# A change to a kernel

A Trainium2 kernel in raw Bass. Each change is traced through the code before it is run; then its result is given, and at the end why.

## The inputs

From the reference program:

~~~python
D_MODEL = 1024
BATCH = 1
SEQ = 512
DEPTH = 1
HEAD_DIM = 64
N_HEADS = 8
N_KV_HEADS = 2
GROUP = N_HEADS // N_KV_HEADS
WINDOW = 128
BLOCK = 128
ATTN_SCALE = HEAD_DIM ** -0.5
ATTN_WIDTH = N_HEADS * HEAD_DIM
KV_WIDTH = N_KV_HEADS * HEAD_DIM
CONV_GROUPS = 8
CONV_WIDTH = CONV_GROUPS * 64
CONV_K = 3
IN_WIDTH = ATTN_WIDTH + 2 * KV_WIDTH + 3 * CONV_WIDTH + 2 * D_MODEL
D_FF = 2816
FFN_CONV_K = 3
NORM_EPS = 1e-5
DEPTH_2 = 2
CHUNK = 64
MIX_WIDTH = D_MODEL
ATT_HEADS = 8
ATT_HEAD_DIM = 64
ATT_WIDTH = ATT_HEADS * ATT_HEAD_DIM
LEFT_CHUNKS = 8
BAND = (LEFT_CHUNKS + 1) * CHUNK
REL_CLIP = 256
RET_HEADS = 4
RET_HEAD_DIM = 128
RET_WIDTH = RET_HEADS * RET_HEAD_DIM
SPLIT_WIDTHS = (ATT_WIDTH, ATT_WIDTH, ATT_WIDTH, ATT_WIDTH,
                RET_WIDTH, RET_WIDTH, RET_WIDTH, RET_WIDTH)
IN_WIDTH_2 = sum(SPLIT_WIDTHS)
EPS = 1e-6
ROPE_BASE = 10000.0
NEG_INF = -1e30
_drawn_inputs = setup_inputs
def setup_inputs(seed=0):
    out = dict(first_inputs(seed))
    for name, value in second_inputs(seed + 1).items():
        if name != "x":
            out[name + "_2"] = value
    return out
def setup_inputs(seed=0):
    import zlib
    import numpy as np
    out = dict(_drawn_inputs(seed))
    spreads = {}
    factors = {'sinks': 7.599, 'ffn_norm': 2.922, 'rel_bias_2': 8.0, 'final_gain_2': 2.867}
    for name, (base, spread) in spreads.items():
        noise = np.random.default_rng([zlib.crc32(name.encode()), seed]).standard_normal(out[name].shape)
        drawn = base * np.exp(spread * noise) if base else spread * noise
        out[name] = __import__('jax').numpy.asarray(drawn.astype(out[name].dtype))
    for name, factor in factors.items():
        out[name] = (out[name] * factor).astype(out[name].dtype)
    return out
~~~

## The kernel

This version passes the check below. Parts that the changes do not touch are left out, as marked.

~~~python
from contextlib import ExitStack
import numpy as np
import concourse.bass as bass
from concourse import mybir
F32 = mybir.dt.float32
F32R = mybir.dt.float32r
I32 = mybir.dt.int32
ALU = mybir.AluOpType
ACT = mybir.ActivationFunctionType
P = 128
SEQ = 512
NB = SEQ // P
D = 1024
KT = D // P
D_FF = 2816
FT = D_FF // P
BAND = 639
MASKED = -1e30
NO_MAX = -3e38
EPS1, EPS2 = 1e-5, 1e-6
RET_HEADS, RET_DIM = 4, 128
FF_PASSES = FT // 2
IN1, BRANCH, OUT1, UP, DOWN = 0, 34, 42, 50, 94
IN2, OUT2, LAYER_UNITS = 116, 148, 40
UNITS = IN2 + 2 * LAYER_UNITS
LAYERS = 2
IN1_TILES = [0, 1, 2, 3, 4, 5, 6, 7, 10, 11, 14, 15, 8, 9, 12, 13, 16, 17] + list(range(18, 34))
IN2_PANELS = [256 * i for i in list(range(6)) + list(range(8, 14)) + [6, 7, 14, 15]]
DOWN_ORDER = [0, 2, 1, 3, 4, 6, 5, 7]
ATT2 = 22
SPREAD_SLOTS = (9, 13, 17)
ATT1 = 20
C_MIX, C_BIN, C_FFN, C_FIN, C_GAIN, C_FGAIN, C_CONV = 0, 8, 42, 50, 58, 74, 82
N_COLS = 94
def emptied(u):
    return u + 1 if u < DOWN else u - IN2 + DOWN + 8 + 1
def shape_constants():
    c = np.arange(SEQ)[None, :]
    p = np.arange(P)[:, None]
    table = np.zeros((P, RET_HEADS * SEQ + 2), np.float32)
    for h in range(RET_HEADS):
        log_g = np.log1p(-(2.0 ** (-5.0 - h)))
        decay = np.exp(np.abs(c - p) * log_g) * RET_DIM ** -0.5
        decay[(p >= 64) & (c < 64)] = 0.0
        table[:, h * SEQ:(h + 1) * SEQ] = decay
    inv = 1.0 / (np.float32(10000.0) ** np.linspace(0.0, 1.0, 64, dtype=np.float32))
    table[:, RET_HEADS * SEQ] = np.concatenate([inv, inv]).astype(np.float32)
    table[:, RET_HEADS * SEQ + 1] = np.where(np.arange(P) < 64, -1.0, 1.0)
    return table
def two_pi_parts(scale):
    rest, parts = 2 * np.pi * scale, []
    for _ in range(5):
        unit = 2.0 ** (np.floor(np.log2(rest)) - 8)
        part = np.floor(rest / unit) * unit
        parts.append(float(part))
        rest -= part
    return parts
# ... lines 58 to 61 left out
):
    constants = nc.inline_tensor(shape_constants(), name="shape_constants")
    constants = constants if isinstance(constants, bass.AP) else constants.ap()
    band_rows = nc.dram_tensor("band_rows", (16, BAND + 1), F32, kind="Internal").ap()
    base = (nc.sbuf_base + 63) // 64 * 64
    K = 1024
    placed = [base]
    def keep(name, shape, dt):
        size = int(np.prod(shape[1:])) * 4
        t = nc.alloc_sbuf_tensor_at(name, shape, dt, offset=placed[0])
        placed[0] += (size + 31) // 32 * 32
        return t
    ident = keep("ident", [P, P], F32)
# ... lines 75 to 84 left out
    factor = keep("factor", [P, SEQ], F32)
# ... lines 86 to 105 left out
    def at(name, shape, dt, kb):
        size = int(np.prod(shape[1:])) * 4
        end = region + int(kb * K) + size
        assert end <= 229344, (name, end - 229344)
        return nc.alloc_sbuf_tensor_at(name, shape, dt, offset=region + int(kb * K))
# ... lines 111 to 153 left out
    straight = at("straight", [P, SEQ], F32, 76)
    swapped = at("swapped", [P, SEQ], F32, 78)
    gate2 = at("gate2", [P, 4, SEQ], F32, 80)
    decayed = at("decayed", [P, 2, SEQ], F32, 88)
    y_hi = at("y_hi", [P, KT, SEQ], F32R, 8)
    y_lo = at("y_lo", [P, KT, SEQ], F32R, 52)
    angle = at("angle", [P, SEQ], F32, 88)
    gained = at("gained", [P, 2, SEQ], F32, 88)
    turns_i = nc.alloc_sbuf_tensor_at("turns_i", [P, SEQ], I32, offset=squares_at)
    turns_f = nc.alloc_sbuf_tensor_at("turns_f", [P, SEQ], F32, offset=squares_at + 4 * SEQ)
    out_rows = at("out_rows", [P, NB, D], F32, 28)
    scaled = at("scaled", [P, 2, SEQ], F32, 44)
    main = [nc.alloc_psum_tensor(f"main{i}", [P, SEQ], F32) for i in range(4)]
    aux = [nc.alloc_psum_tensor(f"aux{i}", [P, SEQ], F32) for i in range(4)]
    def soft1(i, half, n):
        return (soft1_pair[:, i % 3, half, 0:n] if i % 3 < 2 else squares[:, 0, half * 256:half * 256 + n])
    def soft2(i, half, n):
        return soft2_pair[:, i % 3, half, 0:n] if i % 3 < 2 else squares[:, half, 0:n]
    def sem(name):
        return nc.alloc_semaphore(name)
    x_loaded = [sem(f"x_loaded{i}") for i in range(4)]
    mix_loaded = sem("mix_loaded")
    vec_loaded = sem("vec_loaded")
    raw_loaded = [sem("raw_loaded0"), sem("raw_loaded1")]
    bias_loaded = sem("bias_loaded")
    band_stored = sem("band_stored")
    rel_loaded = sem("rel_loaded")
    const_loaded = sem("const_loaded")
    out_stored = sem("out_stored")
    hi_ready = sem("hi_ready")
    lo_ready = sem("lo_ready")
    unit_done = sem("unit_done")
    bank_empty = sem("bank_empty")
    ident_ready = sem("ident_ready")
    vec_turned = sem("vec_turned")
    cols_ready = sem("cols_ready")
    x_turned = sem("x_turned")
# ... lines 191 to 215 left out
    probs_ready = sem("probs_ready")
    probs_turned = sem("probs_turned")
    turned_ready = sem("turned_ready")
    mixed = sem("mixed")
    mixed_read = sem("mixed_read")
# ... lines 221 to 260 left out
        def __init__(self, engine, semaphore):
            self.engine, self.semaphore, self.n = engine, semaphore, 0
            self.counts = {}
        def then(self, instruction):
            self.n += 1
            instruction.then_inc(self.semaphore, 1)
        def settle(self):
            self.engine.wait_ge(self.semaphore, self.counts.get(self.n, self.n))
        def enter_pass(self, passes_before, per_pass):
            self.first = self.n
            self.counts = {self.n + j: self.engine.snap(passes_before * per_pass + (self.n + j))
                           for j in range(1, per_pass + 1)}
        def leave_loop(self, passes):
            self.n, self.counts = self.first + passes * (self.n - self.first), {}
    def snapped(engine, values):
        return [v if isinstance(v, int) else engine.snap(v) for v in values]
    def pass_taps(j, i):
        return taps[:].rearrange("p (j g i c) -> p j g i c", j=3, g=2, c=2)[:, j, :, bass.ds(i, 1), :]\
            .rearrange("p j g i c -> p j g (i c)")
    def tile_rows(w, k0, kn, c0, cn):
        return w[k0 * P:(k0 + kn) * P, c0:c0 + cn].rearrange("(k p) c -> p k c", p=P)
    def first_slot(u):
        return 2 * (u - ATT1)
    def att_step(i):
        return i // NB, i % NB
# ... lines 286 to 288 left out
    def _(sp):
        def panel(n, first, second):
            if n >= 2:
                sp.wait_ge(lo_ready, 2 * n - 2)
            load(n % 2, first, second)
        def load(slot, first, second):
            sp.dma_start(raw[:, slot, 0:4, :], first).then_inc(raw_loaded[slot], 16)
            sp.dma_start(raw[:, slot, 4:8, :], second).then_inc(raw_loaded[slot], 16)
        def projection(n, w, c0):
            panel(n, tile_rows(w, 0, 4, c0, 256), tile_rows(w, 4, 4, c0, 256))
        def x_chunk(c):
            sp.dma_start(x_rows[:, :, 256 * c:256 * c + 256],
                         x[0, :, 256 * c:256 * c + 256].rearrange("(b p) d -> p b d", p=P))\
                .then_inc(x_loaded[c], 16)
# ... lines 303 to 360 left out
        for b in range(NB):
            sp.wait_ge(out_ready, b + 1)
            sp.dma_start(out[0, b * P:(b + 1) * P, :], out_rows[:, b, :]).then_inc(out_stored, 16)
        sp.wait_ge(out_stored, 16 * NB)
    @block.tensor
    def _(pe):
        def products(u, bank, rows, right_hi, right_lo, first, last, waits=None):
            for j, r in enumerate(rows):
                if waits:
                    waits(j)
                hi, lo = w_hi[:, u % 4, r, :], w_lo[:, u % 4, r, :]
                pe.matmul(bank, hi, right_hi[j], start=first and j == 0, stop=False)
                pe.matmul(bank, hi, right_lo[j], start=False, stop=False)
                done = pe.matmul(bank, lo, right_hi[j], start=False, stop=last and j == len(rows) - 1)
            return done
        def operands_wait(u):
            pe.wait_ge(lo_ready, u + 1)
            if u >= 4:
                pe.wait_ge(bank_empty, emptied(u - 4))
        def project(u, phase, order=tuple(range(KT)), middle=None, hi=x_hi, lo=x_lo, ready=x_ready,
                    wait=False):
            operands_wait(u)
            bank = main[u % 4][:]
            def tile_wait(j):
                if wait:
                    pe.wait_ge(ready, KT * phase + j + 1)
            for part in range(2):
                some = order[4 * part:4 * part + 4]
                done = products(u, bank, some, [hi[:, k, :] for k in some], [lo[:, k, :] for k in some],
                                part == 0, part == 1, lambda j, part=part: tile_wait(4 * part + j))
                if part == 0 and middle:
                    middle()
            done.then_inc(unit_done, 1)
        def sum_tokens(column, *squared):
            for b in range(NB):
                for j, tile in enumerate(squared):
                    done = pe.matmul(aux[3][:, column + b:column + b + 1], tile[:, b * P:(b + 1) * P],
                                     mean[:, 0:1], start=j == 0, stop=j == len(squared) - 1)
            return done
        def sum_norm(count, norms=1):
            pe.wait_ge(sq_added, count)
            if norms == 2:
                pe.wait_ge(final_added, KT)
            for which in range(norms):
                done = sum_tokens(NB * which, sum_sq[:, which, :])
            done.then_inc(norm_summed, 1)
        def spread_diagonal():
            pe.matmul(aux[3][:], ones[:], diag_hi[:].rearrange("p b s -> p (b s)"),
                      start=True, stop=False)
            return pe.matmul(aux[3][:], ones[:], diag_lo[:].rearrange("p b s -> p (b s)"),
                             start=False, stop=True)
        def spread_factor(index):
            pe.wait_ge(diagonal_ready, index + 1)
            if index == 3:
                pe.wait_ge(factor_ready, 3)
            spread_diagonal().then_inc(factor_spread, 1)
        def turn_v(source, index, bank):
            for b in range(NB):
                done = pe.transpose(bank[:, b * P:(b + 1) * P], source[:, b * P:(b + 1) * P], ident[:])
            done.then_inc(v_turned, 1)
        def mix(i, step, blocks, value, turned):
            pe.wait_ge(turned_ready, 2 * i + 2)
            if i >= 1:
                pe.wait_ge(mixed_read, i)
            for j, kb in enumerate(blocks):
                for half in range(2):
                    rows = slice(64 * half, 64 * half + 64)
                    done = pe.matmul(aux[3][rows, 0:P], value(kb, half),
                                     turned[:, half, j * P:(j + 1) * P],
                                     start=j == 0, stop=j == len(blocks) - 1)
            done.then_inc(mixed, 1)
        def turn(i, half, n, soft):
            pe.wait_ge(probs_ready, 2 * i + half + 1)
            if 2 * i + half >= 1:
                pe.wait_ge(turned_ready, 2 * i + half)
            for j in range(n):
                done = pe.transpose(aux[2][:, j * P:(j + 1) * P],
                                    soft(i, half, n * P)[:, j * P:(j + 1) * P], ident[:])
            done.then_inc(probs_turned, 1)
        def score(i, query, key, n):
            for half in range(2):
                if i >= 1:
                    pe.wait_ge(peaked, 2 * i - 1 + half)
                rows = slice(64 * half, 64 * half + 64)
                pe.matmul(aux[half][:, 0:n * P], query[rows], key[rows], start=True, stop=True)\
                    .then_inc(scored, 1)
        def attention_slot(s, first, blocks, query, key, value, soft, turned):
            if 3 <= s < 19:
                mix(first + s - 3, s - 3, blocks(s - 3), value(s - 3), turned)
            if 2 <= s < 18:
                turn(first + s - 2, 0, len(blocks(s - 2)), soft)
            if s < 16:
                score(first + s, query(s), key(s), len(blocks(s)))
            if 2 <= s < 18:
                turn(first + s - 2, 1, len(blocks(s - 2)), soft)
        pe.wait_ge(ident_ready, 1)
        pe.wait_ge(mix_loaded, 16)
        pe.transpose(aux[3][:, 0:KT], vec_rows[0:KT, :], ident[0:KT, 0:KT]).then_inc(vec_turned, 1)
        def turn_x(k):
            pe.wait_ge(x_loaded[k // 2], 16)
            if k == 3:
                pe.wait_ge(cols_ready, 1)
            if k >= 4:
                pe.wait_ge(h_ready, k - 3)
            for b in range(NB):
                done = pe.transpose(aux[k % 4][:, b * P:(b + 1) * P], x_rows[:, b, k * P:(k + 1) * P],
                                    ident[:])
            done.then_inc(x_turned, 1)
        turn_x(0)
        turn_x(1)
        for k in range(KT):
            if k + 2 < KT:
                turn_x(k + 2)
# ... lines 474 to 492 left out
        def slot1(s):
            attention_slot(s, 0, blocks1, query1, key1, value1, soft1, turned1)
# ... lines 495 to 525 left out
        with pe.Fori(1, FF_PASSES) as i:
            weights = snapped(pe, [4 * i + UP + part + 1 for part in range(4)])
            banks = snapped(pe, [4 * i + UP + part - 3 for part in range(4)])
            for part in range(4):
                u = UP + part
                pe.wait_ge(lo_ready, weights[part])
                pe.wait_ge(bank_empty, banks[part])
                products(u, main[u % 4][:], range(KT), [x_hi[:, k, :] for k in range(KT)],
                         [x_lo[:, k, :] for k in range(KT)], True, True).then_inc(unit_done, 1)
        for u in range(DOWN, IN2):
            panel, c = divmod(u - DOWN, 2)
            pe.wait_ge(lo_ready, u + 1)
            for j in (2 * panel, 2 * panel + 1):
                half, k = j // 11, 2 * (j % 11)
                if half == 1 and k == 0 and c == 0:
                    pe.wait_ge(bank_empty, emptied(DOWN - 1))
                pe.wait_ge(g_ready, k + 2)
                for ch in range(2):
# ... lines 544 to 552 left out
        for layer in range(LAYERS):
            u0 = IN2 + LAYER_UNITS * layer
            def slot2(s, layer=layer):
                attention_slot(s, 16 + 16 * layer, blocks2, query2, key2, value2, soft2, turned2)
            def ret_mix(r, layer=layer):
                n = 16 * layer + r
                head, j = divmod(r, NB)
                pe.wait_ge(ret_decayed, n + 1)
                if j == 0:
                    if n:
                        pe.wait_ge(ret_read, 4 * layer + head)
                    pe.wait_ge(v_ready, 1 + 8 * layer + 4 + head + 1)
                pe.matmul(aux[2][:, j * P:SEQ], rv[:, j, head * P:(head + 1) * P],
                          decayed[:, r % 2, 0:SEQ - j * P], start=j == 0, stop=j == NB - 1,
                          skip_group_check=True).then_inc(ret_mixed, 1)
# ... lines 568 to 588 left out
            for i in range(32):
                u = u0 + i
                def slot(s, i=i, layer=layer):
                    if s % 2 == 0 and 9 <= s // 2 <= 12 or s % 2 == 0 and 21 <= s // 2 <= 24:
                        t = s // 2 - 9 if s // 2 <= 12 else s // 2 - 21 + 4
                        pe.wait_ge(bank_empty, emptied(u0 + s // 2 - 1))
                        if t == 4:
                            pe.wait_ge(mixed_read, 16 * (layer + 2))
# ... lines 597 to 608 left out
                def middle(i=i, layer=layer):
                    slot(2 * i)
                    if i == 1 and layer == 1:
                        sum_norm(4 * KT)
                    if i == 2 and layer == 1:
                        spread_factor(4)
                    if i == 3 and layer == 0:
                        spread_factor(3)
# ... lines 617 to 623 left out
                def spread_last(layer=layer):
                    pe.wait_ge(ret_diagonal, 4 * layer + RET_HEADS)
                    spread_diagonal().then_inc(ret_spread, 1)
# ... lines 627 to 646 left out
    def _(act):
# ... lines 648 to 650 left out
        def preload(function):
            act.activation(unused[:], ident[:, 0:1], function)
        act.wait_ge(ident_ready, 1)
        preload(ACT.Copy)
        def split(u, loaded=None, done=None):
            if u >= UNITS:
                return
            n = u // 2
            act.wait_ge(raw_loaded[n % 2], 32 * (n // 2 + 1) if loaded is None else loaded)
            if u >= 4:
                act.wait_ge(unit_done, u - 3 if done is None else done)
            act.activation(w_hi[:, u % 4, :, :], raw[:, n % 2, :, (u % 2) * P:(u % 2 + 1) * P],
                           ACT.Copy).then_inc(hi_ready, 1)
        def input_tile(n, k, gain):
            act.activation(x_hi[:, k, :], h[:, k, :], ACT.Copy, scale=gain).then_inc(x_hi_ready, 1)
            square(n, k)
        def square(n, k, two=False):
            last_use = n if n % KT == 0 else n - 1
            if last_use >= 1:
                act.wait_ge(sq_added, last_use)
            if two:
                if n > 2 * KT + 1:
                    act.wait_ge(final_added, n - 2 * KT - 1)
                act.activation(gained[:, n % 2, :], h[:, k, :], ACT.Square,
                               scale=cols[:, C_FIN + k:C_FIN + k + 1])
            act.activation(squares[:, n % 2, :], h[:, k, :], ACT.Square)\
                .then_inc(sq_ready, 1)
        def norm_root(index, norms):
            act.wait_ge(norm_inverted, index + 1)
            act.activation(r_tok[:, 0:norms, :], r_tok[:, 0:norms, :], ACT.Sqrt).then_inc(root_ready, 1)
        def spread(index, target):
            act.wait_ge(factor_spread, index + 1)
            act.activation(target[:], aux[3][:], ACT.Copy).then_inc(factor_ready, 1)
        def exps(i, n, soft, sink=None):
            for half in range(2):
                act.wait_ge(peak_ready, 2 * i + half + 1)
                negative = neg_peak[:, i % 2, half:half + 1]
                if sink is not None:
                    head = sink + half
                    act.activation(sink_exp[:, i % 2, half:half + 1], sink_cols[:, head:head + 1],
                                   ACT.Exp, bias=negative)
                block = soft(i, half, n * P)
                act.activation(block, block, ACT.Exp, bias=negative,
                               accum_out=total[:, i % 2, half:half + 1]).then_inc(exp_ready, 1)
        def copy_turned(i, half, n, turned):
            act.wait_ge(probs_turned, 2 * i + half + 1)
            if i >= 1:
                act.wait_ge(mixed, i)
            act.activation(turned[:, half, 0:n * P], aux[2][:, 0:n * P], ACT.Copy)\
                .then_inc(turned_ready, 1)
        def attention_slot(s, first, blocks, soft, turned, sink):
            if 2 <= s < 18:
                copy_turned(first + s - 2, 0, blocks(s - 2), turned)
            if s < 16:
                exps(first + s, blocks(s), soft, sink(s))
            if 2 <= s < 18:
                copy_turned(first + s - 2, 1, blocks(s - 2), turned)
        act.wait_ge(cols_ready, 1)
        for k in range(KT):
            act.wait_ge(h_ready, k + 1)
            act.activation(x_hi[:, k, :], h[:, k, :], ACT.Copy, scale=cols[:, C_MIX + k:C_MIX + k + 1])\
                .then_inc(x_hi_ready, 1)
            if k == 0:
                split(0)
                split(1)
            square(k, k)
            if k in (4, 6):
                split(k // 2)
        act.wait_ge(cols_ready, 2)
        split(4)
        norm_root(0, 1)
        spread(0, factor)
        blocks1 = lambda s: min(s % NB + 1, 2)
        def slot1(s):
            attention_slot(s, 0, blocks1, soft1, turned1, lambda s: 2 * (s // NB))
        def attn_round(t):
            act.wait_ge(mixed_read, 4 * t + 4)
            act.activation(attn_hi[:, t, :], q1[:, t, :], ACT.Copy).then_inc(attn_hi_ready, 1)
        for u in range(IN1, BRANCH):
            tile = IN1_TILES[u]
# ... lines 731 to 737 left out
            if u < 6:
                act.wait_ge(bank_empty, u + 1)
                row = q1[:, u, :] if u < 4 else k_raw[:] if u == 4 else v_raw[:]
                if u == 4:
# ... lines 742 to 750 left out
            if u == 7:
                act.wait_ge(v_turned, 1)
                turned_v = aux[3][:].rearrange("p (b g d) -> p b g d", b=NB, g=2)
                act.activation(v_rows[:], turned_v, ACT.Copy).then_inc(v_ready, 1)
            if u in (10, 11, 16, 17):
                act.wait_ge(bank_empty, u + 1)
                act.activation(cx[:, u % 2, :], cx[:, u % 2, :], ACT.Identity, bias=bias)\
                    .then_inc(biased, 1)
            if u in (11, 12, 17, 18):
                t = (11, 12, 17, 18).index(u)
                act.wait_ge(conv_made, t + 1)
                act.activation(conv_hi[:, t, :], conv_f[:], ACT.Copy).then_inc(conv_hi_ready, 1)
            if u - ATT1 in (3, 5, 7, 9):
                attn_round((u - ATT1 - 3) // 2)
        def open_gates(m):
            act.wait_ge(bank_empty, 18 + 8 + m + 1)
            for g in range(2):
                tile = 8 * g + m
                done = act.activation(gates[:, tile, :], gates[:, tile, :], ACT.Sigmoid,
                                      bias=cols[:, C_BIN + 18 + tile:C_BIN + 19 + tile])
            done.then_inc(gate_ready, 1)
        open_gates(0)
        for u in range(BRANCH, OUT1):
# ... lines 774 to 778 left out
            act.wait_ge(merge_made, m + 1)
            act.activation(merged_hi[:, m, :], gates[:, m, :], ACT.Copy).then_inc(merged_hi_ready, 1)
        for u in range(OUT1, UP):
            m = u - OUT1
            act.wait_ge(unit_done, u + 1)
            split(u + 4)
            act.wait_ge(bank_empty, u + 1)
            input_tile(KT + m, m, cols[:, C_FFN + m:C_FFN + m + 1])
        norm_root(1, 1)
        def finish_gate(part, count):
            target = gate_y[:, part, :]
            act.wait_ge(up_made, count)
            act.activation(target, target, ACT.Silu).then_inc(silu_ready, 1)
        def finish_value(part, k, count):
            act.wait_ge(g_made, count)
            act.activation(g_hi[:, bass.ds(k, 1), :].rearrange("p k s -> p (k s)"), val_y[:, part, :],
                           ACT.Copy).then_inc(g_hi_ready, 1)
        def feed_forward(i, first):
            units = snapped(act, [4 * i + UP + j for j in range(5)])
            panels = snapped(act, [32 * i + 32 * ((UP + 4 + 2 * j) // 4 + 1) for j in range(2)])
# ... lines 799 to 804 left out
            for part in range(4):
# ... lines 806 to 808 left out
                if first and part == 0:
                    spread(1, factor)
                act.wait_ge(bank_empty, units[part + 1])
                if not first:
                    act.wait_ge(g_made if part < 2 else g_ready, (before, now)[part % 2])
# ... lines 814 to 833 left out
        for u in range(DOWN, IN2):
# ... lines 835 to 842 left out
            if panel in (5, 10):
                n0 = (0 if panel == 5 else 4) + 2 * c
                for n in (n0, n0 + 1):
                    k = DOWN_ORDER[n]
                    act.wait_ge(bank_empty, DOWN + n + 1)
                    act.activation(x_hi[:, k, :], h[:, k, :], ACT.Copy, scale=gg[:, k:k + 1])\
                        .then_inc(x_hi_ready, 1)
# ... lines 850 to 854 left out
        for layer in range(LAYERS):
            u0 = IN2 + LAYER_UNITS * layer
            def slot2(s, layer=layer):
                attention_slot(s, 16 + 16 * layer, blocks2, soft2, turned2, lambda s: None)
            def ret_norm(head, layer=layer):
                act.wait_ge(ret_read, 4 * layer + head + 1)
                act.activation(squares[:, head % 2, :], rq[:, head, :], ACT.Square)\
                    .then_inc(ret_squared, 1)
            def ret_root(head, layer=layer):
                act.wait_ge(ret_inverted, 4 * layer + head + 1)
                act.activation(r_tok[:, 0, :], r_tok[:, 0, :], ACT.Sqrt).then_inc(ret_root_ready, 1)
            def slot(s, layer=layer):
                if ATT2 <= s < ATT2 + 19:
                    slot2(s - ATT2)
                r = s - 43
                if 4 <= r <= 16 and r % 4 == 0:
                    ret_norm(r // 4 - 1)
                if r >= 7 and (r - 7) % 4 == 0:
                    ret_root((r - 7) // 4)
# ... lines 874 to 881 left out
            for i in range(32):
# ... lines 883 to 890 left out
                if 13 <= i < 21:
                    act.wait_ge(bank_empty, emptied(u - 1))
                    if layer or i > 13:
                        act.wait_ge(rotated, 8 * layer + i - 13)
# ... lines 895 to 908 left out
                if i >= 24:
                    n = 8 * layer + i - 24
                    act.wait_ge(bank_empty, emptied(u))
                    act.activation(gate2[:, u % 4, :], gate2[:, u % 4, :], ACT.Silu)\
                        .then_inc(silu_ready, 1)
# ... lines 914 to 918 left out
            act.wait_ge(y_made, 8 * layer + 8)
            act.activation(y_hi[:, 7, :], gate2[:, (u0 + 31) % 4, :], ACT.Copy).then_inc(y_hi_ready, 1)
            split(u0 + 35)
            if layer == LAYERS - 1:
                preload(ACT.Sqrt)
            for i in range(8):
                u = u0 + 32 + i
                act.wait_ge(unit_done, u + 1)
                split(u + 4)
                act.wait_ge(bank_empty, emptied(u))
                n = (3 + layer) * KT + i
                if layer < LAYERS - 1:
# ... lines 931 to 939 left out
        act.activation(out_rows[:, :, (KT - 1) * P:], aux[1][:].rearrange("p (b d) -> p b d", b=NB),
                       ACT.Copy).then_inc(out_copied, 1)
        norm_root(4, 1)
    @block.vector
    def _(dve):
        steps = Steps(dve, vector_step)
        def split(u, rounded=None, done=None):
            if u >= UNITS:
                return
            n = u // 2
            dve.wait_ge(hi_ready, u + 1 if rounded is None else rounded)
            if u >= 4:
                dve.wait_ge(unit_done, u - 3 if done is None else done)
            dve.tensor_tensor(w_lo[:, u % 4, :, :], raw[:, n % 2, :, (u % 2) * P:(u % 2 + 1) * P],
                              w_hi[:, u % 4, :, :].bitcast(F32), ALU.subtract).then_inc(lo_ready, 1)
        def input_rest(n, k, gain):
            dve.wait_ge(x_hi_ready, n + 1)
            dve.scalar_tensor_tensor(x_lo[:, k, :], h[:, k, :], gain, x_hi[:, k, :].bitcast(F32),
                                     ALU.mult, ALU.subtract).then_inc(x_ready, 1)
        def invert_norm(index, eps, two=False):
            dve.wait_ge(norm_summed, index + 1)
            steps.then(dve.tensor_scalar(r_tok[:, 0, :], aux[3][:, 0:NB], eps, None, ALU.add))
            steps.settle()
            if two:
                steps.then(dve.scalar_tensor_tensor(r_tok[:, 1, :], r_tok[:, 0, :], EPS2,
                                                    aux[3][:, NB:2 * NB], ALU.mult, ALU.add))
                steps.settle()
            norms = slice(0, 2 if two else 1)
            dve.reciprocal(r_tok[:, norms, :], r_tok[:, norms, :]).then_inc(norm_inverted, 1)
        def make_diagonal(which, ready=diagonal_ready):
            for b in range(NB):
                steps.then(dve.tensor_scalar(diag_hi[:, b, :], ident[:], r_tok[:, which, b:b + 1], None,
                                             ALU.mult))
            steps.settle()
            for b in range(NB):
                done = dve.scalar_tensor_tensor(diag_lo[:, b, :], ident[:], r_tok[:, which, b:b + 1],
                                                diag_hi[:, b, :].bitcast(F32), ALU.mult, ALU.subtract)
            done.then_inc(ready, 1)
        def apply_factor(u, target, scale=None):
            if scale is None:
                dve.tensor_tensor(target, main[u % 4][:], factor[:], ALU.mult).then_inc(bank_empty, 1)
            else:
                dve.scalar_tensor_tensor(target, main[u % 4][:], scale, factor[:], ALU.mult, ALU.mult)\
                    .then_inc(bank_empty, 1)
        def soften(i, n, table, scale, start, soft):
            for half in range(2):
                dve.wait_ge(scored, 2 * i + half + 1)
                if i >= 3:
                    dve.wait_ge(probs_turned, 2 * (i - 3) + half + 1)
                dve.tensor_tensor_reduce(
                    soft(i, half, n * P), aux[half][:, 0:n * P], table(half), scale,
                    start(half), ALU.add, ALU.max, peak[:, i % 2, half:half + 1]).then_inc(peaked, 1)
            for half in range(2):
                dve.wait_ge(peaked, 2 * i + half + 1)
                dve.tensor_scalar(neg_peak[:, i % 2, half:half + 1], peak[:, i % 2, half:half + 1],
                                  -1.0, None, ALU.mult).then_inc(peak_ready, 1)
        def read_mixed(i, t, b, target):
            dve.wait_ge(mixed, i + 1)
            dve.tensor_copy(target[:, t, b * P:(b + 1) * P], aux[3][:, 0:P]).then_inc(mixed_read, 1)
        def normalise(i, n, soft, with_sink):
            for half in range(2):
                dve.wait_ge(exp_ready, 2 * i + half + 1)
# ... lines 1002 to 1007 left out
            for half in range(2):
                block = soft(i, half, n * P)
                dve.tensor_scalar(block, block, share[:, i % 2, half:half + 1], None, ALU.mult)\
                    .then_inc(probs_ready, 1)
        dve.wait_ge(vec_turned, 1)
        dve.tensor_copy(cols[:, C_MIX:C_MIX + KT], aux[3][:, 0:KT]).then_inc(cols_ready, 1)
# ... lines 1014 to 1043 left out
        def slot1(s):
            if s < 16:
                n = min(s % NB + 1, 2)
                table = window[:, 256 - n * P:256]
                soften(s, n, lambda half: table, 0.125,
                       lambda half: sink_cols[:, 2 * (s // NB) + half:2 * (s // NB) + half + 1], soft1)
            if 1 <= s < 17:
                normalise(s - 1, min((s - 1) % NB + 1, 2), soft1, True)
            if 3 <= s < 19:
                read_mixed(s - 3, (s - 3) // NB, (s - 3) % NB, q1)
        def attn_rest(t):
            dve.wait_ge(attn_hi_ready, t + 1)
            dve.tensor_tensor(attn_lo[:, t, :], q1[:, t, :], attn_hi[:, t, :].bitcast(F32),
                              ALU.subtract).then_inc(attn_ready, 1)
# ... lines 1058 to 1082 left out
        for u in range(IN1, BRANCH):
# ... lines 1084 to 1093 left out
            if u in (11, 12, 17, 18):
                t = (11, 12, 17, 18).index(u)
                dve.wait_ge(bank_empty, u)
                convolve(t, t % 2)
            if u - ATT1 in (3, 5, 7, 9):
                attn_rest((u - ATT1 - 3) // 2)
        def merged_rest(m):
            dve.wait_ge(merge_made, m + 1)
            dve.wait_ge(merged_hi_ready, m + 1)
            dve.tensor_tensor(merged_lo[:, m, :], gates[:, m, :], merged_hi[:, m, :].bitcast(F32),
                              ALU.subtract).then_inc(merged_ready, 1)
        for u in range(BRANCH, OUT1):
# ... lines 1106 to 1109 left out
            dve.tensor_tensor(gates[:, 8 + m, :], aux[u % 4][:], gates[:, 8 + m, :], ALU.mult)\
                .then_inc(bank_empty, 1)
            steps.settle()
            dve.wait_ge(bank_empty, u + 1)
            dve.tensor_tensor(gates[:, m, :], gates[:, m, :], gates[:, 8 + m, :], ALU.add)\
                .then_inc(merge_made, 1)
# ... lines 1116 to 1118 left out
        merged_rest(KT - 1)
        def add_residual(u, k, bank):
            dve.tensor_tensor(h[:, k, :], bank, h[:, k, :], ALU.add).then_inc(bank_empty, 1)
        for u in range(OUT1, UP):
            m = u - OUT1
# ... lines 1124 to 1126 left out
            if m >= 1:
                input_rest(KT + m - 1, m - 1, cols[:, C_FFN + m - 1:C_FFN + m])
        dve.wait_ge(bank_empty, UP)
        input_rest(2 * KT - 1, KT - 1, cols[:, C_FFN + KT - 1:C_FFN + KT])
        invert_norm(1, EPS1)
        dve.wait_ge(root_ready, 2)
        make_diagonal(0)
        def convolve_ff(part, bank, tile, pair):
            target = (gate_y if part < 2 else val_y)[:, part % 2, :]
            tap = lambda j: early_taps[:, j, part // 2, part % 2:part % 2 + 1]
            dve.wait_ge(bank_empty, bank)
            dve.wait_ge(conv_started, tile)
            steps.then(dve.scalar_tensor_tensor(target, up_in[:, part % 2, 1:SEQ + 1], tap(1), target,
# ... lines 1140 to 1143 left out
            if part >= 2:
                dve.wait_ge(up_made, tile)
                dve.wait_ge(silu_ready, pair)
                dve.tensor_tensor(target, target, gate_y[:, part % 2, :], ALU.mult).then_inc(g_made, 1)
        def gated_rest(part, k, count):
            dve.wait_ge(g_made, count)
            dve.wait_ge(g_hi_ready, count)
            tile = [t[:, bass.ds(k, 1), :].rearrange("p k s -> p (k s)") for t in (g_lo, g_hi)]
            dve.tensor_tensor(tile[0], val_y[:, part % 2, :], tile[1].bitcast(F32), ALU.subtract)\
                .then_inc(g_ready, 1)
        def feed_forward(i, first):
            units = snapped(dve, [4 * i + UP + j for j in range(9)])
            tiles = snapped(dve, [4 * i + j for j in range(-1, 4)])
# ... lines 1157 to 1187 left out
        def take_turns(coarse):
            steps.settle()
            steps.then(dve.tensor_scalar(turns_f[:], angle[:], 1.0 / (2 * np.pi * coarse), None, ALU.mult))
            steps.settle()
            steps.then(dve.tensor_copy(turns_i[:], turns_f[:]))
            steps.settle()
            steps.then(dve.tensor_copy(turns_f[:], turns_i[:]))
            for part in two_pi_parts(coarse):
                steps.settle()
                steps.then(dve.scalar_tensor_tensor(angle[:], turns_f[:], -part, angle[:],
                                                    ALU.mult, ALU.add))
# ... lines 1199 to 1220 left out
        def add_gained(n0):
            for n in (n0, n0 + 1):
                dve.wait_ge(sq_ready, 2 * KT + n + 1)
                if n:
                    dve.wait_ge(final_added, n)
                    dve.tensor_tensor(sum_sq[:, 1, :], sum_sq[:, 1, :], gained[:, n % 2, :], ALU.add)\
                        .then_inc(final_added, 1)
                else:
                    dve.tensor_copy(sum_sq[:, 1, :], gained[:, 0, :]).then_inc(final_added, 1)
        for u in range(DOWN, IN2):
# ... lines 1231 to 1236 left out
            if panel in (5, 10):
# ... lines 1238 to 1240 left out
                for ch in range(2):
                    n = (0 if panel == 5 else 4) + 2 * c + ch
                    k = DOWN_ORDER[n]
                    dve.wait_ge(bank_empty, DOWN + n + 1)
                    input_rest(2 * KT + n, k, gg[:, k:k + 1])
            if u in (DOWN + 11, DOWN + 12):
# ... lines 1247 to 1253 left out
        for layer in range(LAYERS):
            u0 = IN2 + LAYER_UNITS * layer
            def slot2(s, layer=layer):
                i = 16 + 16 * layer + s
                t, b = divmod(s, NB)
                if s < 16:
                    soften(i, b + 1, lambda half: rel[:, 2 * t + half, (b + 1) * P - 1::-1], 1.0,
                           lambda half: NO_MAX, soft2)
                if 1 <= s < 17:
                    normalise(i - 1, (s - 1) % NB + 1, soft2, False)
                if 3 <= s < 19:
                    read_mixed(i - 3, (s - 3) // NB, (s - 3) % NB, q2)
            def norm_head(head, layer=layer):
                dve.wait_ge(ret_spread, 4 * layer + head + 1)
                dve.tensor_tensor(rq[:, head, :], aux[3][:], rq[:, head, :], ALU.mult)\
                    .then_inc(ret_normed, 1)
# ... lines 1270 to 1295 left out
            def slot(s):
                if ATT2 <= s < ATT2 + 19:
                    if s == ATT2:
                        dve.wait_ge(masked, layer + 1)
                    slot2(s - ATT2)
                if s >= 43:
                    if s == 43 and layer == 0:
                        dve.wait_ge(decay_loaded, 16)
                    ret_slot(s - 43)
            def rotate_straight(n):
                dve.wait_ge(swap_ready, n + 1)
                dve.tensor_tensor(straight[:], straight[:], cos_t[:], ALU.mult)\
                    .then_inc(straight_ready, 1)
            def gate_tile(t, u, layer=layer):
                dve.wait_ge(silu_ready, 2 * 11 + 8 * layer + t + 1)
                source = q2[:, t, :] if t < 4 else rq[:, t - 4, :]
                if t >= 4:
                    dve.wait_ge(ret_normed, 4 * layer + t - 3)
                dve.tensor_tensor(gate2[:, u % 4, :], gate2[:, u % 4, :], source, ALU.mult)\
                    .then_inc(y_made, 1)
            def gate_rest(t, u, layer=layer):
                dve.wait_ge(y_hi_ready, 8 * layer + t + 1)
                dve.tensor_tensor(y_lo[:, t, :], gate2[:, u % 4, :], y_hi[:, t, :].bitcast(F32),
                                  ALU.subtract).then_inc(y_ready, 1)
# ... lines 1320 to 1373 left out
            for i in range(8):
# ... lines 1375 to 1381 left out
                else:
                    dve.wait_ge(bank_empty, emptied(u))
                    if i >= 2:
                        dve.wait_ge(out_turned, i - 1)
                    dve.tensor_scalar(scaled[:, i % 2, :], h[:, i, :], cols[:, C_FGAIN + i:C_FGAIN + i + 1],
                                      None, ALU.mult).then_inc(scaled_ready, 1)
            if layer < LAYERS - 1:
                dve.wait_ge(bank_empty, emptied(u0 + 39))
                input_rest(3 * KT + 7, 7, cols[:, C_GAIN + KT + 7:C_GAIN + KT + 8])
        invert_norm(4, EPS2)
# ... lines 1392 to 1397 left out
    def _(pool):
# ... lines 1399 to 1413 left out
        def gather(n0, norms_read, tiles=KT):
            for k in range(tiles):
                tile = squares[:, k % 2, :]
                pool.wait_ge(sq_ready, n0 + k + 1)
                if k == 0:
                    if norms_read:
                        pool.wait_ge(norm_summed, norms_read)
                    pool.tensor_copy(sum_sq[:, 0, :], tile).then_inc(sq_added, 1)
                else:
                    pool.wait_ge(sq_added, n0 + k)
                    pool.tensor_tensor(sum_sq[:, 0, :], sum_sq[:, 0, :], tile, ALU.add)\
                        .then_inc(sq_added, 1)
# ... lines 1426 to 1431 left out
        for layer in range(LAYERS):
            pool.wait_ge(rel_loaded, 16 * (layer + 1))
            pool.memset(rel[0:64, :, 0:64], MASKED).then_inc(masked, 1)
            for n in range(8 * layer, 8 * layer + 8):
# ... lines 1436 to 1441 left out
                target = (rq if n % 8 < 4 else rk)[:, n % 4, :]
                pool.tensor_tensor(target, straight[:], swapped[:], ALU.add).then_inc(rotated, 1)
            gather((3 + layer) * KT, 3 + layer, tiles=KT if layer < LAYERS - 1 else KT - 1)
    block_cm.__exit__(None, None, None)
_INS = ["x", "mix_norm", "w_in", "b_in", "sinks", "conv_w", "w_attn_branch", "w_conv_branch", "w_out",
        "ffn_norm", "w_up", "ffn_conv_w", "w_down", "final_norm", "positions_2", "norm_gain_2",
        "w_in_2", "w_out_2", "rel_bias_2", "final_gain_2"]
_OUT = ((1, 512, 1024), "float32")
def kernel(**inputs):
# ... lines 1451 to 1456 left out
    for name in _INS:
        a = _np.ascontiguousarray(inputs[name])
        arrays[f"in_{name}_dram"] = a
        args.append(nc.dram_tensor(f"in_{name}_dram", a.shape, _mybir.dt.from_np(a.dtype),
                                   kind="ExternalInput").ap())
    shape, dtype = _OUT
    args.append(nc.dram_tensor("out_dram", shape, _mybir.dt.from_np(_np.dtype(dtype)),
# ... lines 1464 to 1468 left out
~~~

## The check

Each version is built for the chip and then run in the instruction-level simulator with its race detector on. The run must end, and the outputs must be finite and agree with the reference within bounds. A version can fail by a data race, a semaphore race, a deadlock, NaN or inf, wrong values, a read of memory that it has not written, or a refusal by the build. The simulator fills memory that was never written with NaN and refuses most reads of bytes that still belong to an earlier tile.

## Change 1, to the kernel above

~~~diff
--- before.py
+++ after.py
@@ -169,6 +169,12 @@
         return (soft1_pair[:, i % 3, half, 0:n] if i % 3 < 2 else squares[:, 0, half * 256:half * 256 + n])
     def soft2(i, half, n):
         return soft2_pair[:, i % 3, half, 0:n] if i % 3 < 2 else squares[:, half, 0:n]
+    def turned_block(n, half, j):
+        if n <= 2:
+            return aux[2][:, (2 * half + j) * P:(2 * half + j + 1) * P]
+        if half == 0:
+            return aux[2][:, j * P:(j + 1) * P]
+        return aux[3][:, (j + 1) * P:(j + 2) * P] if j < 3 else aux[1][:, 3 * P:4 * P]
     def sem(name):
         return nc.alloc_semaphore(name)
     x_loaded = [sem(f"x_loaded{i}") for i in range(4)]
@@ -419,7 +425,7 @@
                 done = pe.transpose(bank[:, b * P:(b + 1) * P], source[:, b * P:(b + 1) * P], ident[:])
             done.then_inc(v_turned, 1)
         def mix(i, step, blocks, value, turned):
-            pe.wait_ge(turned_ready, 2 * i + 2)
+            pe.wait_ge(turned_ready, i + 1)
             if i >= 1:
                 pe.wait_ge(mixed_read, i)
             for j, kb in enumerate(blocks):
@@ -429,14 +435,15 @@
                                      turned[:, half, j * P:(j + 1) * P],
                                      start=j == 0, stop=j == len(blocks) - 1)
             done.then_inc(mixed, 1)
-        def turn(i, half, n, soft):
-            pe.wait_ge(probs_ready, 2 * i + half + 1)
-            if 2 * i + half >= 1:
-                pe.wait_ge(turned_ready, 2 * i + half)
-            for j in range(n):
-                done = pe.transpose(aux[2][:, j * P:(j + 1) * P],
-                                    soft(i, half, n * P)[:, j * P:(j + 1) * P], ident[:])
-            done.then_inc(probs_turned, 1)
+        def turn(i, n, soft):
+            if i >= 1:
+                pe.wait_ge(turned_ready, i)
+            for half in range(2):
+                pe.wait_ge(probs_ready, 2 * i + half + 1)
+                for j in range(n):
+                    done = pe.transpose(turned_block(n, half, j),
+                                        soft(i, half, n * P)[:, j * P:(j + 1) * P], ident[:])
+                done.then_inc(probs_turned, 1)
         def score(i, query, key, n):
             for half in range(2):
                 if i >= 1:
@@ -445,14 +452,12 @@
                 pe.matmul(aux[half][:, 0:n * P], query[rows], key[rows], start=True, stop=True)\
                     .then_inc(scored, 1)
         def attention_slot(s, first, blocks, query, key, value, soft, turned):
+            if s < 16:
+                score(first + s, query(s), key(s), len(blocks(s)))
             if 3 <= s < 19:
                 mix(first + s - 3, s - 3, blocks(s - 3), value(s - 3), turned)
             if 2 <= s < 18:
-                turn(first + s - 2, 0, len(blocks(s - 2)), soft)
-            if s < 16:
-                score(first + s, query(s), key(s), len(blocks(s)))
-            if 2 <= s < 18:
-                turn(first + s - 2, 1, len(blocks(s - 2)), soft)
+                turn(first + s - 2, len(blocks(s - 2)), soft)
         pe.wait_ge(ident_ready, 1)
         pe.wait_ge(mix_loaded, 16)
         pe.transpose(aux[3][:, 0:KT], vec_rows[0:KT, :], ident[0:KT, 0:KT]).then_inc(vec_turned, 1)
@@ -692,19 +697,26 @@
                 block = soft(i, half, n * P)
                 act.activation(block, block, ACT.Exp, bias=negative,
                                accum_out=total[:, i % 2, half:half + 1]).then_inc(exp_ready, 1)
-        def copy_turned(i, half, n, turned):
-            act.wait_ge(probs_turned, 2 * i + half + 1)
+        def copy_turned(i, n, turned):
             if i >= 1:
                 act.wait_ge(mixed, i)
-            act.activation(turned[:, half, 0:n * P], aux[2][:, 0:n * P], ACT.Copy)\
-                .then_inc(turned_ready, 1)
+            if n <= 2:
+                act.wait_ge(probs_turned, 2 * i + 2)
+                both = aux[2][:].rearrange("p (h s) -> p h s", h=2)
+                done = act.activation(turned[:, :, 0:n * P], both[:, :, 0:n * P], ACT.Copy)
+            else:
+                act.wait_ge(probs_turned, 2 * i + 1)
+                act.activation(turned[:, 0, 0:n * P], aux[2][:, 0:n * P], ACT.Copy)
+                act.wait_ge(probs_turned, 2 * i + 2)
+                done = act.activation(turned[:, 1, 0:3 * P], aux[3][:, P:4 * P], ACT.Copy)
+                if n == 4:
+                    done = act.activation(turned[:, 1, 3 * P:], aux[1][:, 3 * P:], ACT.Copy)
+            done.then_inc(turned_ready, 1)
         def attention_slot(s, first, blocks, soft, turned, sink):
-            if 2 <= s < 18:
-                copy_turned(first + s - 2, 0, blocks(s - 2), turned)
             if s < 16:
                 exps(first + s, blocks(s), soft, sink(s))
             if 2 <= s < 18:
-                copy_turned(first + s - 2, 1, blocks(s - 2), turned)
+                copy_turned(first + s - 2, blocks(s - 2), turned)
         act.wait_ge(cols_ready, 1)
         for k in range(KT):
             act.wait_ge(h_ready, k + 1)
~~~

### Trace

1. The diff, hunk by hunk.
 - A new `turned_block(n, half, j)` maps transposes. For n <= 2, both halves go to `aux[2]`. For n > 2, half 0 goes to `aux[2]`, and half 1 goes to `aux[3]` columns 128:512 for j < 3 and `aux[1]` columns 384:512 for j = 3.
 - `mix` waits `turned_ready >= i + 1` in place of `2*i + 2`.
 - `turn` handles both halves, with one `turned_ready >= i` wait. `probs_turned` still rises by 2 per step.
 - PE `attention_slot` now runs score, mix, turn.
 - ACT `copy_turned` makes one to three copies and one `turned_ready` increment per step. It now follows `exps`.

2. Do the counts agree? ACT step i raises `turned_ready` to i + 1. Step 0: `turn` has no wait, `probs_turned` reaches 2, the copy sets 1 and `mix(0)` needs 1. Step 16 (first of layer 0): `turn` needs 16, which is the total left by steps 0..15, and `mix(16)` needs 17. Last step, 47: `turn` needs 47 and `mix` needs 48. On ACT, `done.then_inc` sits on the last copy; the ScalarE queue is strict FIFO, and the increment belongs to the last of the copies. Any `turned_ready` wait in omitted lines cannot be judged. The printed counts agree.

3. Can the new order deadlock? PE slot s: `score(s)` needs `peaked` of step s-1. `mix(s-3)` needs `turned_ready` s-2, from ACT slot s-1, and `mixed_read` s-3, from DVE slot s-1. `turn(s-2)` needs `probs_ready` of step s-2, from `normalise(s-2)` in DVE slot s-1. ACT slot s: `exps(s)` needs DVE's `soften(s)`, which needs `score(s)`, now first in the PE slot. `copy_turned(s-2)` then needs `mixed` s-2 and `probs_turned` from the same PE slot. DVE slot s: `soften(s)` needs `turn(s-3)`, from PE slot s-1. At s = 0, 3, 4 and 18 each source lies in an earlier slot or earlier on its queue. No cycle is visible.

4. Layout for n <= 2. Half 1 goes to columns 256 + 128j. `both` splits the bank into two runs of 256 columns, and `both[:, :, 0:n*P]` takes 128 or 256 of each. For n = 1, columns 128:256 are not read. The destination `turned[:, :, 0:n*P]` has the same shape. PE writes `aux[2]` again only after `turned_ready >= i`. This path closes.

5. Layout for n = 3 and 4. Half 0 fills `aux[2][:, 0:n*P]`. Half 1, j = 0, 1, 2 land at 128, 256 and 384 of `aux[3]`, and ACT reads `aux[3][:, P:4 * P]`, 384 columns. For n = 4, j = 3 lands at `aux[1][:, 384:512]`, which is read into `turned[:, 1, 3 * P:]`. ScalarE may read fp32 PSUM. Values are placed correctly if nothing intervenes.

6. Are bytes in `aux[1]` overwritten? Layer 0, local step 3 has n = 4 and is turned in PE slot 5. `score` of local 5 has n = 2, columns 0:256, and local 6 has n = 3, columns 0:384. Local 7 covers 0:512 in slot 7, after `mix` of local 3 in slot 6 waited for its copy. In bytes the regions stay disjoint while the block is live. `start=True` clears written bits of the bank but not data, per the Trainium skill's PSUM page, so ACT would still find the numbers.

7. Are the engines kept apart by bank? That PSUM page says two engines on one bank and quadrant at once collide, even at disjoint columns, and that the guard must be by bank. Take layer 0, local slot 4. PE runs `score(20)`, `mix(17)`, then `turn(18)` with n = 3. `mix(17)` writes `aux[3][rows, 0:P]` and raises `mixed` to 18. DVE then runs `dve.tensor_copy(target[:, t, b * P:(b + 1) * P], aux[3][:, 0:P]).then_inc(mixed_read, 1)`, making `mixed_read` 18.
 What holds `turn(18)`, half 1, back from `aux[3]`? It waits `turned_ready >= 18`, which is the copy of step 17, and `probs_ready >= 37` and `38`. Those come from `normalise(18)` in DVE slot 3, before `read_mixed(17)` in DVE slot 4. No printed wait names `mixed_read` 18; the nearest, in `mix(17)`, asks for 17. PE may therefore write `aux[3]` columns 128:512 on all four quadrants while DVE reads columns 0:128. Only the three half-0 transposes stand between `mix` and the first such write, and they order nothing against DVE.

8. ACT against DVE on the same bank. `copy_turned(18)` waits `mixed` 18 and `probs_turned` 38, then reads `aux[3][:, P:4 * P]`. The DVE read of `mix(17)` also waits only on `mixed` 18. Neither waits for the other, so a second pair is unordered.

9. The `aux[1]` bank. In local slot 5, `score(21)` fills `aux[1][:, 0:256]`, and `soften(21)` reads it on DVE. `turn(19)` then transposes into `aux[1][:, 384:512]` after `probs_ready >= 40`, which comes from DVE slot 4, before `soften(21)`. Its other waits, `turned_ready >= 19` and, through `mix(18)`, `mixed_read >= 18`, also precede that read. None of these waits names `peaked` for step 21. In slot 6, `score(22)` half 1 waits `peaked >= 44` and starts on `aux[1]` with no wait for `turned_ready` 20, while ACT may be reading `aux[1][:, 3 * P:]` for step 19. Both pairs share a bank and quadrants.

10. Does the same question arise in attention 1? There n <= 2, so only `aux[2]` receives transposes. Scores use `aux[0]` and `aux[1]`, each guarded by `peaked`, and `aux[3]` belongs to `mix` and `read_mixed`, guarded by `mixed_read`. The first attention is clean.

11. Weighing. Counts, progress, addresses and byte liveness hold. What remains is unordered access to shared banks in the second attention, first met at global step 18 on `aux[3]` between PE transposes and the DVE read, then on `aux[1]`. The columns are disjoint, so a detector comparing bytes alone would let this through, but the check counts a bank conflict as a data race. The forecast is a PSUM bank race.

Verdict before the run: it fails with a data race (chance of passing: 22 in 100).

### Result

The version failed with a data race.

~~~text
PsumBankConflict: PSUM bank conflict (core 0): DVE READ(aux3) and the earlier PE WRITE(aux3) both use PSUM bank 7, partitions 0-31, and nothing orders them: the earlier instruction is PE instruction #3360 and engine DVE is only synchronized with PE instructions through #3354.
Prior Instruction I-3351 :  PE Matmult out=[dt.float32@aux3_set+384:[[512, 128], [1, 128]]] in=[dt.float32@ident_49_set:[[128, 128], [1, 128]], dt.float32@soft2_pair_117_set+768:[[2048, 128], [1, 128]]] start_tensor_calc=True stop_tensor_calc=True is_transpose=True tile_size=(128, 128) tile_position=(0, 0)  update:S[probs_turned]++1
Current Instruction I-9037 : DVE TensorCopy wait:S[mixed]>=18 out=[dt.float32@q2_106_set+128:[[2048, 128], [1, 128]]] in=[dt.float32@aux3_set:[[512, 128], [1, 128]]]  update:S[mixed_read]++1
~~~

## Trying a fix

Step 7 found this fault: DVE's `read_mixed(17)` waits `mixed` 18, while PE's half-1 transpose of step 18 writes `aux3+384`, same bank 7, with DVE synchronized only through PE #3354. Steps 8 and 9 name sister faults. Half 1 needs one bank, ordered against its previous reader and next writer.

~~~diff
--- before.py
+++ after.py
@@ -173,7 +173,5 @@
         if n <= 2:
             return aux[2][:, (2 * half + j) * P:(2 * half + j + 1) * P]
-        if half == 0:
-            return aux[2][:, j * P:(j + 1) * P]
-        return aux[3][:, (j + 1) * P:(j + 2) * P] if j < 3 else aux[1][:, 3 * P:4 * P]
+        return aux[2 - half][:, j * P:(j + 1) * P]
     def sem(name):
         return nc.alloc_semaphore(name)
@@ -441,10 +439,12 @@
             for half in range(2):
                 pe.wait_ge(probs_ready, 2 * i + half + 1)
+                if n > 2 and half == 1:
+                    pe.wait_ge(peaked, 2 * min(i + 2, 16 * (i // 16 + 1)))
                 for j in range(n):
                     done = pe.transpose(turned_block(n, half, j),
                                         soft(i, half, n * P)[:, j * P:(j + 1) * P], ident[:])
                 done.then_inc(probs_turned, 1)
-        def score(i, query, key, n):
-            for half in range(2):
+        def score(i, query, key, n, halves=(0, 1)):
+            for half in halves:
                 if i >= 1:
                     pe.wait_ge(peaked, 2 * i - 1 + half)
@@ -453,10 +453,14 @@
                     .then_inc(scored, 1)
         def attention_slot(s, first, blocks, query, key, value, soft, turned):
+            shared = 2 <= s < 18 and len(blocks(s - 2)) > 2
             if s < 16:
-                score(first + s, query(s), key(s), len(blocks(s)))
+                score(first + s, query(s), key(s), len(blocks(s)), (0,) if shared else (0, 1))
             if 3 <= s < 19:
                 mix(first + s - 3, s - 3, blocks(s - 3), value(s - 3), turned)
             if 2 <= s < 18:
                 turn(first + s - 2, len(blocks(s - 2)), soft)
+            if s < 16 and shared:
+                pe.wait_ge(turned_ready, first + s - 1)
+                score(first + s, query(s), key(s), len(blocks(s)), (1,))
         pe.wait_ge(ident_ready, 1)
         pe.wait_ge(mix_loaded, 16)
@@ -709,13 +713,11 @@
                 act.activation(turned[:, 0, 0:n * P], aux[2][:, 0:n * P], ACT.Copy)
                 act.wait_ge(probs_turned, 2 * i + 2)
-                done = act.activation(turned[:, 1, 0:3 * P], aux[3][:, P:4 * P], ACT.Copy)
-                if n == 4:
-                    done = act.activation(turned[:, 1, 3 * P:], aux[1][:, 3 * P:], ACT.Copy)
+                done = act.activation(turned[:, 1, 0:n * P], aux[1][:, 0:n * P], ACT.Copy)
             done.then_inc(turned_ready, 1)
         def attention_slot(s, first, blocks, soft, turned, sink):
+            if 2 <= s < 18:
+                copy_turned(first + s - 2, blocks(s - 2), turned)
             if s < 16:
                 exps(first + s, blocks(s), soft, sink(s))
-            if 2 <= s < 18:
-                copy_turned(first + s - 2, blocks(s - 2), turned)
         act.wait_ge(cols_ready, 1)
         for k in range(KT):
~~~

Wide half-1 transposes use only `aux[1]`, after `peaked` shows the previous score read. The next half-1 score waits for their copy, and `aux[3]` keeps only its guarded traffic here. ACT copies before `exps`; otherwise that wait would form a cycle. The single count per step stays. The main risk is a deadlock through left-out work between slots, since PE's half-1 score now depends on ACT's copy; a left-out user of `aux[1]` is another. A pass is more likely than not. Chance of passing: 77 in 100.

The patched version passed the check.

The run confirms that the patch cures the fault and that left-out code causes neither a deadlock nor a conflict on `aux[1]`; the patched version was not run on a chip. "Half 1 needs one bank" is too strong: ordering is needed. The `peaked` wait adds nothing beyond `probs_ready`. Given up are score-first for half 1 beside wide steps, and `exps` ahead of `copy_turned` in every slot. No hunk was tested alone.

## Why change 1 failed

By the Trainium skill's PSUM page, two engines on one bank and quadrant must be ordered, even at disjoint columns. Before the change `mix` was the only writer of `aux[3]` in the printed attention slots, and `mixed_read` held its next write until DVE had read the bank.

The result on a chip would be at risk if the accesses overlapped (not run). The same page gives `PSUM_COLLISION` and mostly wrong data for colliding reads.

The trace in hindsight. The forecast was right, and step 7 decided it. One phrase in that step is false: "No printed wait names `mixed_read` 18". `mix(18)` waits `pe.wait_ge(mixed_read, i)` with i = 18, as step 9 itself says; it is issued one slot after `turn(18)`, so it cannot hold that turn back. The message bears out step 11: the checker objects even at disjoint columns. The ACT/DVE pair of step 8 and the `aux[1]` pairs of step 9 were not reported by the failing run. In the patched version the pair of step 8 is gone, since half 1 no longer uses `aux[3]`. Those of step 9 are ordered: `score` of the same slot fills `aux[1]` only after `turn` and the wait for `turned_ready`.

To carry over. When PSUM output is packed into spare columns of a bank already in use, list every engine's accesses to that bank by quadrant and find what orders each pair of accesses by two different engines in one quadrant; disjoint columns order nothing.
